# Reworked end of the last layer: final down-projection pairs, the closing RMS norm and the output scaling, across all engines

A Trainium2 kernel in raw Bass, reviewed for correctness before it was run.

## The reference

~~~python
import math
import jax, jax.numpy as jnp
from jax import lax
import numpy as np
D_MODEL = 2048
BATCH = 1
SEQ = 256
DEPTH = 2
DEC_BATCH = 8
DEC_SEQ = 4
PAST_LEN = 2048
PAGE_SIZE = 128
MIX_WIDTH = D_MODEL
SWA_WIDTH = MIX_WIDTH // 2
RET_WIDTH = MIX_WIDTH - SWA_WIDTH
SWA_HEADS = 8
SWA_KV_HEADS = 2
SWA_HEAD_DIM = SWA_WIDTH // SWA_HEADS
WINDOW = 128
BLOCK = WINDOW
RET_HEADS = 4
RET_KEY_DIM = RET_WIDTH // RET_HEADS
RET_VAL_DIM = RET_WIDTH // RET_HEADS
RET_CHUNK = 128
ROPE_BASE = 10000.0
N_BUCKETS = 32
MAX_DISTANCE = 128
EPS = 1e-6
_FF_RAW = -(-8 * D_MODEL // 3)
D_FF = -(-_FF_RAW // 256) * 256
_SEG = (SWA_HEADS * SWA_HEAD_DIM, SWA_KV_HEADS * SWA_HEAD_DIM, SWA_KV_HEADS * SWA_HEAD_DIM,
        RET_HEADS * RET_KEY_DIM, RET_HEADS * RET_KEY_DIM, RET_HEADS * RET_VAL_DIM, RET_WIDTH)
IN_COLS = sum(_SEG)
SPLITS = tuple(int(s) for s in np.cumsum(_SEG)[:-1])
kernel_name = "hymba_swa_sink_retention_decode_step"
def _rmsnorm(x, g):
    xf = x.astype(jnp.float32)
    y = xf * lax.rsqrt(jnp.mean(xf * xf, axis=-1, keepdims=True) + EPS)
    return (y * g.astype(jnp.float32)).astype(x.dtype)
def _t5_bucket(dist):
    n = jnp.maximum(dist, 0)
    max_exact = N_BUCKETS // 2
    nf = jnp.maximum(n, 1).astype(jnp.float32)
    large = max_exact + (jnp.log(nf / max_exact) / math.log(MAX_DISTANCE / max_exact)
                         * (N_BUCKETS - max_exact)).astype(jnp.int32)
    large = jnp.minimum(large, N_BUCKETS - 1)
    return jnp.where(n < max_exact, n, large)
def _rotary(x, pos):
    half = x.shape[-1] // 2
    inv = 1.0 / (ROPE_BASE ** jnp.linspace(0.0, 1.0, half, dtype=jnp.float32))
    ang = pos.astype(jnp.float32)[:, None] * inv[None, :]
    cos = jnp.cos(ang)[None, :, None, :]
    sin = jnp.sin(ang)[None, :, None, :]
    xf = x.astype(jnp.float32)
    x1, x2 = xf[..., :half], xf[..., half:]
    return jnp.concatenate([x1 * cos - x2 * sin, x1 * sin + x2 * cos], axis=-1)
def _log_gamma():
    return jnp.log(1.0 - jnp.exp2(-5.0 - jnp.arange(RET_HEADS, dtype=jnp.float32)))
def _project(xn, w_in, pos):
    B, T, _ = xn.shape
    h = jnp.einsum('btd,dc->btc', xn, w_in)
    q_s, k_s, v_s, q_r, k_r, v_r, g_r = jnp.split(h, SPLITS, axis=-1)
    q_s = q_s.reshape(B, T, SWA_HEADS, SWA_HEAD_DIM)
    k_s = k_s.reshape(B, T, SWA_KV_HEADS, SWA_HEAD_DIM)
    v_s = v_s.reshape(B, T, SWA_KV_HEADS, SWA_HEAD_DIM)
    q_r = _rotary(q_r.reshape(B, T, RET_HEADS, RET_KEY_DIM), pos)
    k_r = _rotary(k_r.reshape(B, T, RET_HEADS, RET_KEY_DIM), pos) * (RET_KEY_DIM ** -0.5)
    v_r = v_r.reshape(B, T, RET_HEADS, RET_VAL_DIM).astype(jnp.float32)
    return q_s, k_s, v_s, q_r, k_r, v_r, g_r
def _swa_attend(q, k, v, q_pos, k_pos, sinks, rel_bias):
    B, NB, Q, H, hd = q.shape
    K = k.shape[2]
    G = H // SWA_KV_HEADS
    qg = q.reshape(B, NB, Q, SWA_KV_HEADS, G, hd)
    s = jnp.einsum('bnqkgd,bnjkd->bnkgqj', qg, k).astype(jnp.float32) * (hd ** -0.5)
    delta = q_pos[:, :, None] - k_pos[:, None, :]
    valid = (delta >= 0) & (delta < WINDOW) & (k_pos[:, None, :] >= 0)
    bias = rel_bias.astype(jnp.float32)[_t5_bucket(delta)]
    bias = bias.transpose(0, 3, 1, 2).reshape(NB, SWA_KV_HEADS, G, Q, K)
    s = jnp.where(valid[None, :, None, None], s + bias[None], -1e30)
    sink = sinks.astype(jnp.float32).reshape(SWA_KV_HEADS, G)[None, None, :, :, None, None]
    m = jnp.maximum(jnp.max(s, axis=-1, keepdims=True), sink)
    p = jnp.exp(s - m)
    p = p / (jnp.sum(p, axis=-1, keepdims=True) + jnp.exp(sink - m))
    o = jnp.einsum('bnkgqj,bnjkd->bnqkgd', p.astype(v.dtype), v)
    return o.reshape(B, NB, Q, H * hd)
def _retention_chunk(state, q, k, v):
    C = q.shape[1]
    lg = _log_gamma()
    idx = jnp.arange(C, dtype=jnp.float32)
    diff = idx[:, None] - idx[None, :]
    dmask = jnp.where(diff[None] >= 0, jnp.exp(jnp.maximum(diff, 0.0)[None] * lg[:, None, None]), 0.0)
    s = jnp.einsum('bnhd,bmhd->bhnm', q, k) * dmask[None]
    o = jnp.einsum('bhnm,bmhv->bnhv', s, v)
    q_decay = jnp.exp((idx[:, None] + 1.0) * lg[None, :])
    o = o + jnp.einsum('bnhd,bhdv->bnhv', q, state) * q_decay[None, :, :, None]
    k_decay = jnp.exp((C - 1.0 - idx)[:, None] * lg[None, :])
    new_state = (jnp.exp(C * lg)[None, :, None, None] * state
                 + jnp.einsum('bmhd,bmhv->bhdv', k * k_decay[None, :, :, None], v))
    return new_state, o
def _retention_prompt(q, k, v):
    B, S, H, dk = q.shape
    dv = v.shape[-1]
    nc = S // RET_CHUNK
    def to_chunks(a):
        return a.reshape(B, nc, RET_CHUNK, H, a.shape[-1]).transpose(1, 0, 2, 3, 4)
    s0 = jnp.zeros((B, H, dk, dv), jnp.float32)
    s_fin, o = lax.scan(lambda st, xs: _retention_chunk(st, *xs), s0,
                        (to_chunks(q), to_chunks(k), to_chunks(v)))
    o = o.transpose(1, 0, 2, 3, 4).reshape(B, S, H, dv)
    return o, s_fin
def _mix_out(x, o_swa, o_ret, g_r, w_o):
    B, T = x.shape[:2]
    o_ret = o_ret * lax.rsqrt(jnp.mean(o_ret * o_ret, axis=-1, keepdims=True) + EPS)
    o_ret = o_ret.reshape(B, T, RET_WIDTH) * jax.nn.silu(g_r.astype(jnp.float32))
    cat = jnp.concatenate([o_swa.astype(x.dtype), o_ret.astype(x.dtype)], axis=-1)
    return x + jnp.einsum('btc,cd->btd', cat, w_o)
def _ffn(x, g, w_gate_up, w_down):
    xn = _rmsnorm(x, g)
    a, b = jnp.split(jnp.einsum('btd,df->btf', xn, w_gate_up), 2, axis=-1)
    return x + jnp.einsum('btf,fd->btd', jax.nn.silu(a) * b, w_down)
def setup_inputs(seed: int = 0) -> dict:
    key = jax.random.key(seed)
    ks = jax.random.split(key, 16)
    f32 = jnp.float32
    kv_shape = (DEPTH, DEC_BATCH, WINDOW, SWA_KV_HEADS, SWA_HEAD_DIM)
    return {
        "x_prompt": jax.random.normal(ks[0], (BATCH, SEQ, D_MODEL), f32),
        "x_sample": jax.random.normal(ks[1], (DEC_BATCH, DEC_SEQ, D_MODEL), f32),
        "cache_k_win": jax.random.normal(ks[2], kv_shape, f32),
        "cache_v_win": jax.random.normal(ks[3], kv_shape, f32),
        "state_ret": 0.5 * jax.random.normal(ks[4], (DEPTH, DEC_BATCH, RET_HEADS, RET_KEY_DIM, RET_VAL_DIM), f32),
        "rel_bias": 0.5 * jax.random.normal(ks[5], (N_BUCKETS, SWA_HEADS), f32),
        "w_in": jax.random.normal(ks[6], (DEPTH, D_MODEL, IN_COLS), f32) * D_MODEL ** -0.5,
        "sinks": 0.5 * jax.random.normal(ks[7], (DEPTH, SWA_HEADS), f32),
        "w_o": jax.random.normal(ks[8], (DEPTH, MIX_WIDTH, D_MODEL), f32) * MIX_WIDTH ** -0.5,
        "norm_mix": 1.0 + 0.05 * jax.random.normal(ks[9], (DEPTH, D_MODEL), f32),
        "norm_ffn": 1.0 + 0.05 * jax.random.normal(ks[10], (DEPTH, D_MODEL), f32),
        "w_gate_up": jax.random.normal(ks[11], (DEPTH, D_MODEL, 2 * D_FF), f32) * D_MODEL ** -0.5,
        "w_down": jax.random.normal(ks[12], (DEPTH, D_FF, D_MODEL), f32) * D_FF ** -0.5,
        "norm_final": 1.0 + 0.05 * jax.random.normal(ks[13], (D_MODEL,), f32),
    }
def reference(x_prompt, x_sample, cache_k_win, cache_v_win, state_ret, rel_bias, w_in, sinks,
              w_o, norm_mix, norm_ffn, w_gate_up, w_down, norm_final):
    B, S, _ = x_prompt.shape
    DB, T, _ = x_sample.shape
    nblk = S // BLOCK
    pos_p = jnp.arange(S, dtype=jnp.int32)
    qpos_p = pos_p.reshape(nblk, BLOCK)
    kpos_p = jnp.concatenate([qpos_p - BLOCK, qpos_p], axis=1)
    pos_s = PAST_LEN + jnp.arange(T, dtype=jnp.int32)
    qpos_s = pos_s[None]
    kpos_s = jnp.concatenate([PAST_LEN - WINDOW + jnp.arange(WINDOW, dtype=jnp.int32), pos_s])[None]
    hp, hs = x_prompt, x_sample
    kp_new, vp_new, rp_new, ks_new, vs_new, rs_new = [], [], [], [], [], []
    for l in range(DEPTH):
        xn = _rmsnorm(hp, norm_mix[l])
        q_s, k_s, v_s, q_r, k_r, v_r, g_r = _project(xn, w_in[l], pos_p)
        kb = k_s.reshape(B, nblk, BLOCK, SWA_KV_HEADS, SWA_HEAD_DIM)
        vb = v_s.reshape(B, nblk, BLOCK, SWA_KV_HEADS, SWA_HEAD_DIM)
        k_band = jnp.concatenate([jnp.concatenate([jnp.zeros_like(kb[:, :1]), kb[:, :-1]], axis=1), kb], axis=2)
        v_band = jnp.concatenate([jnp.concatenate([jnp.zeros_like(vb[:, :1]), vb[:, :-1]], axis=1), vb], axis=2)
        o_swa = _swa_attend(q_s.reshape(B, nblk, BLOCK, SWA_HEADS, SWA_HEAD_DIM), k_band, v_band,
                            qpos_p, kpos_p, sinks[l], rel_bias).reshape(B, S, SWA_WIDTH)
        o_ret, st_p = _retention_prompt(q_r, k_r, v_r)
        hp = _mix_out(hp, o_swa, o_ret, g_r, w_o[l])
        hp = _ffn(hp, norm_ffn[l], w_gate_up[l], w_down[l])
        kp_new.append(k_s[:, S - WINDOW:])
        vp_new.append(v_s[:, S - WINDOW:])
        rp_new.append(st_p.astype(x_prompt.dtype))
        xn = _rmsnorm(hs, norm_mix[l])
        q_s, k_s, v_s, q_r, k_r, v_r, g_r = _project(xn, w_in[l], pos_s)
        k_all = jnp.concatenate([cache_k_win[l].astype(k_s.dtype), k_s], axis=1)
        v_all = jnp.concatenate([cache_v_win[l].astype(v_s.dtype), v_s], axis=1)
        o_swa = _swa_attend(q_s[:, None], k_all[:, None], v_all[:, None], qpos_s, kpos_s,
                            sinks[l], rel_bias).reshape(DB, T, SWA_WIDTH)
        st_s, o_ret = _retention_chunk(state_ret[l].astype(jnp.float32), q_r, k_r, v_r)
        hs = _mix_out(hs, o_swa, o_ret, g_r, w_o[l])
        hs = _ffn(hs, norm_ffn[l], w_gate_up[l], w_down[l])
        ks_new.append(k_all[:, -WINDOW:].astype(cache_k_win.dtype))
        vs_new.append(v_all[:, -WINDOW:].astype(cache_v_win.dtype))
        rs_new.append(st_s.astype(state_ret.dtype))
    y_prompt = _rmsnorm(hp, norm_final)
    y_sample = _rmsnorm(hs, norm_final)
    return (y_prompt, y_sample,
            jnp.stack(kp_new), jnp.stack(vp_new), jnp.stack(rp_new),
            jnp.stack(ks_new), jnp.stack(vs_new), jnp.stack(rs_new))
_drawn_inputs = setup_inputs
def setup_inputs(seed=0):
    import zlib
    import numpy as np
    out = dict(_drawn_inputs(seed))
    spreads = {}
    factors = {'sinks': 6.715}
    for name, (base, spread) in spreads.items():
        noise = np.random.default_rng([zlib.crc32(name.encode()), seed]).standard_normal(out[name].shape)
        drawn = base * np.exp(spread * noise) if base else spread * noise
        out[name] = __import__('jax').numpy.asarray(drawn.astype(out[name].dtype))
    for name, factor in factors.items():
        out[name] = (out[name] * factor).astype(out[name].dtype)
    return out
~~~

## The kernel before

This version passed the check below.

Parts that the change does not touch are left out, as marked.

~~~python
from contextlib import ExitStack
import concourse.bass as bass
from concourse import mybir
F32 = mybir.dt.float32
F32R = mybir.dt.float32r
ACT = mybir.ActivationFunctionType
ALU = mybir.AluOpType
AX = mybir.AxisListType
P = 128
D_MODEL = 2048
DEPTH = 2
NP = 256
DB = 8
DT = 4
NS = DB * DT
T = NP + NS
KT = D_MODEL // P
D_FF = 5632
FT = D_FF // P
HEADS = 8
KV = 2
WIN = 128
RH = 4
EPS = 1e-6
SCALE = float(P) ** -0.5
KSCALE = float(256) ** -0.5
PAIR = 2 * P
IN_K, IN_V, IN_QR, IN_KR, IN_VR, IN_GR = 1024, 1280, 1536, 2560, 3584, 4608
COPIES = P // NS
R_IN, R_O, R_FFN, R_DOWN = 0, 22, 30, 74
ROUNDS = 98
P_IN, P_O, P_FFN, P_DOWN = 0, 22, 30, 74
PAIRS_PER_ACC = 41
FULL = (4, 4, 4, 4)
DOWN_ROUNDS = (FULL, FULL, (4, 4, 2, 2))
CREDIT = 2
LEAD = 3
GLEAD = 6
OWN = 4
XLEN = 3 * P
TABLES = {}
# ... lines 42 to 47 left out
TABLE_COLS = _at
FIRST_COLS = TABLES["cos"][0]
BANK_USES = {
# ... lines 51 to 58 left out
BANK_OF = {n: b for uses in BANK_USES.values() for n, b in uses}
# ... lines 60 to 72 left out
def hybrid_trunk(nc, xT, cache_kT, cache_k, cache_v, state, rel_bias, w_in, sinks, sinksT, w_o, gainsT, w_gate_up,
                 w_down, tables, onehot, yT, new_kp, new_vp, new_rp, new_ks, new_vs, new_rs):
    bias_line = nc.dram_tensor("bias_line", (HEADS, XLEN), F32)
    bias_rows = nc.dram_tensor("bias_rows", (HEADS, P, XLEN), F32)
    with ExitStack() as ctx:
        def sb(name, shape, dt=F32):
            return ctx.enter_context(nc.sbuf_tensor(name, shape, dt))
        def sem(name):
            return ctx.enter_context(nc.semaphore(name))
# ... lines 82 to 150 left out
        ps = ctx.enter_context(nc.psum_tensor("ps", [P, 8, 512], F32))
# ... lines 152 to 232 left out
        waited = sem("waited")
        def multiplied(e, r):
            e.wait_ge(ring_used[3], 2 * r + 3)
        def filled(e, name, layer, group=0):
            e.wait_ge(bank_filled[BANK_OF[name]], use_number(name, layer, group) + 1)
        def free(e, name, layer, group=0):
            e.wait_ge(bank_read[BANK_OF[name]], use_number(name, layer, group) + 1)
        def copied(e, name, layer, group=0):
            e.wait_ge(bank_read[BANK_OF[name]], use_number(name, layer, group) + 2)
        def steady(e):
            e.sem_inc(waited, 1)
# ... lines 244 to 248 left out
        def _(sp):
            sp.dma_start(gains[:], gainsT).then_inc(gains_loaded, 16)
            load_x(sp, 0)
            def load_round(r, w, layer, col, kt0=0, sizes=FULL, chunks=4):
                view = w.rearrange("l (t p) n -> p l t n", p=P)
                kt = kt0
# ... lines 255 to 263 left out
                for n, col in enumerate((IN_K, IN_V)):
                    load_round(r0 + n, w_in, layer, col)
                with sp.Fori(0, 4) as i:
                    load_round(r0 + 2 + i, w_in, layer, i * PAIR)
                with sp.Fori(0, RH) as g:
                    for n, col in enumerate((IN_QR, IN_KR, IN_VR, IN_GR)):
                        load_round(r0 + 6 + g * 4 + n, w_in, layer, g * PAIR + col)
                with sp.Fori(0, 8) as i:
                    load_round(r0 + R_O + i, w_o, layer, i * PAIR)
                with sp.Fori(0, FT // 2) as i:
                    load_round(r0 + R_FFN + i * 2, w_gate_up, layer, i * PAIR)
                    load_round(r0 + R_FFN + i * 2 + 1, w_gate_up, layer, i * PAIR + D_FF)
                with sp.Fori(0, 8) as i:
                    for n, sizes in enumerate(DOWN_ROUNDS):
                        load_round(r0 + R_DOWN + i * 3 + n, w_down, layer, i * PAIR, 16 * n, sizes)
            load_round(DEPTH * ROUNDS, w_in, 0, 0, chunks=2)
        @block.scalar
        def _(act):
            def split(r, j0, j1, sizes=FULL):
                for j in range(j0, j1):
                    s, q, n = j // 2, j % 4, sizes[j // 2] // 2
                    act.wait_ge(raw_loaded[s], r * 16 + 16)
                    act.wait_ge(ring_used[q], 2 * r + j // 4 + 1)
                    nc.scalar.activation(w_hi[q][:, 0:n, :], raw[s][:, n * (j % 2):n * (j % 2) + n, :],
                                         ACT.Copy).then_inc(hi_ready[q], 1)
            def split_on(r, lead=LEAD, next_lead=None):
                split(r, lead, 8)
                split(r + 1, 0, next_lead or lead)
            def pair_hi(t, norm):
                steady(act)
                for c in range(2):
                    ins = nc.scalar.activation(xg_hi[:, bass.ds(t + c, 1), :], x_res[:, bass.ds(t + c, 1), :],
                                               ACT.Copy, scale=gains[:, norm, bass.ds(t + c, 1)])
                ins.then_inc(xg_hi_ready, 1)
            def pair_squares(t, n):
                act.wait_ge(sq_added, n + 1)
                steady(act)
                nc.scalar.activation(pair_tmp[:], x_res[:, bass.ds(t, 2), :], ACT.Square).then_inc(sq_ready, 1)
            def residual_pair(t, norm, n):
                pair_hi(t, norm)
                pair_squares(t, n)
            def rms(name, layer):
                filled(act, name, layer)
                nc.scalar.activation(rstd[:], bank(name, T), ACT.Sqrt, bias=eps,
                                     scale=1.0 / D_MODEL).then_inc(bank_read[BANK_OF[name]], 1)
            def copy_out(dst, name, cols, parts=P, c0=0, done=True):
                ins = nc.scalar.activation(dst, bank(name, cols, parts, c0), ACT.Copy)
                if done:
                    ins.then_inc(bank_read[BANK_OF[name]], 1)
                return ins
            nc.scalar.preload_act_table(ACT.Square)
# ... lines 315 to 326 left out
            act.wait_ge(setup_filled, 1)
            nc.scalar.activation(setup_rows[:, 0:XLEN], ps[0:HEADS, 4, 0:XLEN], ACT.Copy).then_inc(bank_read[4], 1)
            nc.scalar.activation(sink_s[:], ps[:, 5, 0:DEPTH], ACT.Copy).then_inc(bank_read[5], 1)
            act.drain().then_inc(rows_ready, 1)
            for layer in range(DEPTH):
# ... lines 332 to 353 left out
                with act.Fori(0, RH) as g:
# ... lines 355 to 377 left out
                    def normalise(h):
# ... lines 379 to 381 left out
                        nc.scalar.activation(probs[h][:, P:P + NP], probs[h][:, P:P + NP], ACT.Copy,
                                             scale=s[:, 1:2]).then_inc(probs_ready, 1)
                    exponentials(0)
                    split(r + 1, 1, 4)
# ... lines 386 to 429 left out
                    for b in range(2):
                        ins = nc.scalar.activation(kr_tok[:, b, :], bank("kr_tok", PAIR, P, PAIR * b), ACT.Copy,
                                                   scale=table("kdecay")[:, bass.ds(g * 2 + b, 1)])
                    ins.then_inc(bank_read[BANK_OF["kr_tok"]], 1)
                    split(r + 3, 2, 3)
                    filled(act, "kr_copies", layer, g)
                    steady(act)
                    nc.scalar.activation(k_stack[:], bank("kr_copies", PAIR), ACT.Copy,
                                         scale=table("kdecay_s")[:, bass.ds(g, 1)]).then_inc(k_hi_ready, 1)
                    split(r + 3, 3, 5)
                    filled(act, "vr_tok", layer, g)
                    copy_out(vr_tok[:], "vr_tok", 512)
                    filled(act, "vr_copies", layer, g)
                    nc.scalar.activation(v_stack[:], bank("vr_copies", PAIR), ACT.Copy).then_inc(v_hi_ready, 1)
                    split(r + 3, 5, 7)
                    def own_keys(b0, b1):
                        for b in range(b0, b1):
                            if b >= OWN:
                                filled(act, f"st{b - OWN}", layer, g)
                            nc.scalar.activation(k_own[:, b % OWN, :], k_stack[:].bitcast(F32), ACT.Copy,
                                                 scale=table("own_rows")[:, b:b + 1]).then_inc(own_ready, 1)
                    act.wait_ge(k_stacked, done + 1)
                    own_keys(0, OWN)
# ... lines 453 to 468 left out
                    nc.scalar.activation(rot_tmp[:, 0, :], bank("gnorm", T), ACT.Sqrt, bias=eps,
                                         scale=1.0 / PAIR).then_inc(bank_read[BANK_OF["gnorm"]], 1)
                    act.wait_ge(gate_raw, done + 1)
                    nc.scalar.activation(gate[:], gate[:], ACT.Silu).then_inc(gate_ready, 1)
# ... lines 473 to 475 left out
                    nc.scalar.activation(cat_hi[:, bass.ds(g * 2 + HEADS, 2), :], vr[:],
                                         ACT.Copy).then_inc(cat_hi_ready, 1)
                split(r0 + R_O, GLEAD, GLEAD + 1)
                with act.Fori(0, 4) as i:
                    for c in range(2):
                        split_on(r0 + R_O + i * 2 + c, GLEAD + 1)
                        n = layer * 16 + i * 2 + c
                        act.wait_ge(x_new, n + 1)
                        pair_squares(i * 4 + 2 * c, n + 8)
                        pair_hi(i * 4 + 2 * c, layer * 2 + 1)
# ... lines 486 to 489 left out
                nc.scalar.preload_act_table(ACT.Silu)
                def gate_up(i, t_hi, first=False):
                    r = r0 + R_FFN + i * 2
                    n = layer * (FT // 2) + i
                    if not first:
                        split_on(r)
                        split(r + 1, LEAD, 4)
                    act.wait_ge(ffn_gate, n + 1)
                    nc.scalar.activation(pair_tmp[:], pair_tmp[:], ACT.Silu).then_inc(ffn_silu, 1)
                    split(r + 1, GLEAD if first else 4, 8)
                    split(r + 2, 0, LEAD)
                    act.wait_ge(hid_ready32, n + 1)
                    steady(act)
                    nc.scalar.activation(t_hi, pair_tmp[:], ACT.Copy).then_inc(hid_hi_ready, 1)
                gate_up(0, cat_hi[:, 0:2, :], first=True)
                with act.Fori(1, KT // 2) as i:
                    gate_up(i, cat_hi[:, bass.ds(i * 2, 2), :])
                with act.Fori(0, (FT - KT) // 2) as i:
                    gate_up(i + KT // 2, hid_hi[:, bass.ds(i * 2, 2), :])
                split(r0 + R_DOWN, LEAD, LEAD + 1)
                with act.Fori(0, 4) as i:
                    for c in range(2):
                        r = r0 + R_DOWN + i * 6 + 3 * c
                        split(r, LEAD + 1, 8)
                        split(r + 1, 0, 8)
                        split(r + 2, 0, 8, DOWN_ROUNDS[2])
                        split(r + 3, 0, LEAD + 1)
                        n = layer * 16 + 8 + i * 2 + c
                        act.wait_ge(x_new, n + 1)
                        pair_squares(i * 4 + 2 * c, n + 8)
                        pair_hi(i * 4 + 2 * c, layer * 2 + 2)
            rms("rms_mix", DEPTH)
            for i in range(4):
                act.wait_ge(y_ready, 4 * i + 4)
                act.dma_start(yT.rearrange("(t p) n -> p t n", p=P)[:, 4 * i:4 * i + 4, :],
                              x_res[:, 4 * i:4 * i + 4, :]).then_inc(out_stored, 16)
            act.wait_ge(out_stored, 64)
        @block.vector
        def _(dve):
            def split(r, j0, j1, sizes=FULL):
                for j in range(j0, j1):
                    s, q, n = j // 2, j % 4, sizes[j // 2] // 2
                    dve.wait_ge(hi_ready[q], 2 * r + j // 4 + 1)
                    nc.vector.tensor_tensor(w_lo[q][:, 0:n, :], raw[s][:, n * (j % 2):n * (j % 2) + n, :],
                                            w_hi[q][:, 0:n, :].bitcast(F32),
                                            ALU.subtract).then_inc(split_ready[q], 1)
            def split_on(r, lead=LEAD, next_lead=None):
                split(r, lead, 8)
                split(r + 1, 0, next_lead or lead)
            def lo_of_pair(t, norm, n):
                dve.wait_ge(xg_hi_ready, n + 1)
                for c in range(2):
                    ins = nc.vector.scalar_tensor_tensor(
# ... lines 543 to 563 left out
            nc.vector.tensor_tensor(setup_squares[:, 3 * KT // 4:, :], x_res[:, 3 * KT // 4:, :],
                                    x_res[:, 3 * KT // 4:, :], ALU.mult).then_inc(sq_ready, KT // 2)
            dve.wait_ge(consts_loaded, 16)
            for layer in range(DEPTH):
# ... lines 568 to 585 left out
                with dve.Fori(0, RH) as g:
                    done = layer * RH + g
                    r = r0 + 6 + g * 4
                    def scores(h):
# ... lines 590 to 596 left out
                        nc.vector.scalar_tensor_tensor(probs[h][:, P:P + NP], bank(f"s{h}", NP, P, P), SCALE,
                                                       biasT[:, h, :], ALU.mult,
                                                       ALU.add).then_inc(bank_read[BANK_OF[f"s{h}"]], 1)
                        dve.drain()
                        nc.vector.tensor_reduce(s[:, 0:1], probs[h][:, 0:P], AX.X, ALU.max)
                        nc.vector.tensor_reduce(s[:, 1:2], probs[h][:, P:P + NP], AX.X, ALU.max)
                        dve.drain()
                        nc.vector.tensor_scalar(s[:, 2:4], s[:, 0:2], s[:, 10:11], -1.0, ALU.max,
                                                ALU.mult).then_inc(negmax_ready, 1)
                    def invert_sum(h):
                        dve.wait_ge(exp_ready, done * 2 + h + 1)
# ... lines 608 to 610 left out
                        nc.vector.reciprocal(s[:, 0:2], s[:, 8:10]).then_inc(sum_inverted, 1)
                    def rotate(x, a, r, scale, r_split):
                        multiplied(dve, r)
                        nc.vector.scalar_tensor_tensor(rot_tmp[:], acc[a], scale, over_pair(cos_std[:]), ALU.mult,
                                                       ALU.mult)
                        nc.vector.scalar_tensor_tensor(pair_tmp[:], acc[a], scale, over_pair(sin_std[:]), ALU.mult,
                                                       ALU.mult).then_inc(acc_read[a], 1)
                        split(r_split, 3, 4)
                        dve.drain()
                        nc.vector.tensor_tensor(x[:, 0, :], rot_tmp[:, 0, :], pair_tmp[:, 1, :], ALU.subtract)
                        nc.vector.tensor_tensor(x[:, 1, :], pair_tmp[:, 0, :], rot_tmp[:, 1, :], ALU.add)
                    def head_lo(h):
                        dve.wait_ge(cat_hi_ready, done * 4 + h + 1)
                        nc.vector.tensor_tensor(cat_lo[:, bass.ds(g + 4 * h, 1), 0:NP], bank(f"pv{h}", NP).unsqueeze(1),
                                                cat_hi[:, bass.ds(g + 4 * h, 1), 0:NP].bitcast(F32),
                                                ALU.subtract).then_inc(bank_read[BANK_OF[f"pv{h}"]], 1)
                    split(r, GLEAD, 7)
                    scores(0)
# ... lines 629 to 655 left out
                    nc.vector.tensor_scalar(samp_p[:], samp_p[:], stats[:, 22:23], None,
                                            ALU.mult).then_inc(samp_probs, 1)
                    split(r + 2, 0, 1)
                    filled(dve, "pT1", layer, g)
# ... lines 660 to 680 left out
                    for h in range(2):
                        where = [x[:, 4 * h:4 * h + 4, bass.ds(g * 2 * DT + NP, 2 * DT)].rearrange(
                            "p h (b t) -> p b h t", b=2) for x in (cat_lo, cat_hi)]
                        ins = nc.vector.tensor_tensor(
                            where[0], samp_heads(h), where[1].bitcast(F32), ALU.subtract)
                    ins.then_inc(bank_read[BANK_OF["samp_oT"]], 1)
                    dve.sem_inc(group_used, 1)
                    split(r + 3, 0, 2)
                    dve.wait_ge(k_hi_ready, done + 1)
                    for p0 in (NS, 3 * NS):
                        ins = nc.vector.scalar_tensor_tensor(
                            k_stack[p0:p0 + NS, :], bank("kr_copies", PAIR, NS, 0, p0),
                            cst[p0:p0 + NS, bass.ds(g + TABLES["kdecay_s"][0], 1)],
                            k_stack[p0:p0 + NS, :].bitcast(F32), ALU.mult, ALU.subtract)
                    ins.then_inc(bank_read[BANK_OF["kr_copies"]], 1)
                    dve.drain().then_inc(k_stacked, 1)
                    split(r + 3, 2, 3)
# ... lines 698 to 709 left out
                    nc.vector.tensor_tensor(inner, inner, table("fold"),
                                            ALU.add).then_inc(bank_read[BANK_OF["ret_s"]], 1)
                    split(r + 3, 3, 5)
                    dve.wait_ge(v_hi_ready, done + 1)
                    nc.vector.scalar_tensor_tensor(state_o[:], bank("vr_copies", PAIR), table("v_rows"), state_o[:],
                                                   ALU.mult, ALU.add).then_inc(o_stacked, 1)
                    nc.vector.tensor_tensor(v_stack[2 * NS:P, :], bank("vr_copies", PAIR, 2 * NS, 0, 2 * NS),
                                            v_stack[2 * NS:P, :].bitcast(F32),
                                            ALU.subtract).then_inc(bank_read[BANK_OF["vr_copies"]], 1)
                    dve.drain().then_inc(v_stacked, 1)
                    split(r + 3, 5, 7)
                    dve.wait_ge(state_loaded, done * 32 + 32)
                    def update_states(b0, b1):
                        for b in range(b0, b1):
                            filled(dve, f"st{b}", layer, g)
                            s = st[:, 2 * b:2 * b + 2, :]
                            ins = nc.vector.scalar_tensor_tensor(
                                s, s, table("gammaC")[:, bass.ds(g, 1)],
                                bank(f"st{b}", 512).rearrange("p (k n) -> p k n", k=2), ALU.mult,
                                ALU.add)
                            ins.then_inc(bank_read[BANK_OF[f"st{b}"]], 1)
                    update_states(0, 1)
                    split(r + 3, 7, 8)
# ... lines 733 to 743 left out
                    copied(dve, "gnorm", layer, g)
                    nc.vector.reciprocal(rot_tmp[:, 0, :], rot_tmp[:, 0, :])
                    dve.drain()
                    for v in range(2):
                        nc.vector.tensor_tensor(vr[:, v, :], bank(f"o{v}", T), rot_tmp[:, 0, :],
                                                ALU.mult).then_inc(bank_read[BANK_OF[f"o{v}"]], 1)
                    split(r + 4, 4, 5)
                    dve.drain()
                    dve.wait_ge(gate_ready, done + 1)
                    nc.vector.tensor_tensor(vr[:], vr[:], gate[:], ALU.mult).then_inc(mixed_ready, 1)
                    split(r + 4, 5, GLEAD)
                    dve.wait_ge(cat_hi_ready, done * 4 + 4)
                    nc.vector.tensor_tensor(cat_lo[:, bass.ds(g * 2 + HEADS, 2), :], vr[:],
                                            cat_hi[:, bass.ds(g * 2 + HEADS, 2), :].bitcast(F32),
                                            ALU.subtract).then_inc(cat_ready, 1)
                def add_to_residual(a, r, i, c):
                    multiplied(dve, r)
                    xs = x_res[:, bass.ds(i * 4 + 2 * c, 2), :]
                    nc.vector.tensor_tensor(xs, acc[a], xs, ALU.add).then_inc(acc_read[a], 1)
                    dve.drain().then_inc(x_new, 1)
                split(r0 + R_O, GLEAD, GLEAD + 1)
                with dve.Fori(0, 4) as i:
                    for c in range(2):
                        split_on(r0 + R_O + i * 2 + c, GLEAD + 1, GLEAD)
                        add_to_residual(c, r0 + R_O + i * 2 + c, i, c)
                        split(r0 + R_O + i * 2 + c + 1, GLEAD, GLEAD + 1)
                        lo_of_pair(i * 4 + 2 * c, layer * 2 + 1, layer * 16 + i * 2 + c + 8)
                split_on(r0 + R_FFN, GLEAD + 1, GLEAD)
                reciprocal_std("rms_ffn", layer)
                def gate_up(i, t_hi, t_lo, first=False):
                    r = r0 + R_FFN + i * 2
                    n = layer * (FT // 2) + i
                    if not first:
                        split_on(r)
                    evacuate(pair_tmp[:], 0, r).then_inc(acc_read[0], 1)
                    dve.drain().then_inc(ffn_gate, 1)
                    split(r + 1, GLEAD if first else 3, 6)
                    dve.wait_ge(ffn_silu, n + 1)
                    nc.vector.tensor_tensor(pair_tmp[:], pair_tmp[:], over_pair(rstd[:]), ALU.mult)
                    split(r + 1, 6, 8)
                    split(r + 2, 0, 3)
                    multiplied(dve, r + 1)
                    nc.vector.tensor_tensor(pair_tmp[:], acc[1], pair_tmp[:], ALU.mult).then_inc(acc_read[1], 1)
                    dve.drain().then_inc(hid_ready32, 1)
                    dve.wait_ge(hid_hi_ready, n + 1)
                    nc.vector.tensor_tensor(t_lo, pair_tmp[:], t_hi.bitcast(F32), ALU.subtract).then_inc(hid_ready, 1)
                gate_up(0, cat_hi[:, 0:2, :], cat_lo[:, 0:2, :], first=True)
                with dve.Fori(1, KT // 2) as i:
                    gate_up(i, cat_hi[:, bass.ds(i * 2, 2), :], cat_lo[:, bass.ds(i * 2, 2), :])
                with dve.Fori(0, (FT - KT) // 2) as i:
                    gate_up(i + KT // 2, hid_hi[:, bass.ds(i * 2, 2), :], hid_lo[:, bass.ds(i * 2, 2), :])
                split(r0 + R_DOWN, LEAD, LEAD + 1)
                with dve.Fori(0, 4) as i:
                    for c in range(2):
                        r = r0 + R_DOWN + i * 6 + 3 * c
                        split(r, LEAD + 1, 8)
                        split(r + 1, 0, 8)
                        split(r + 2, 0, 8, DOWN_ROUNDS[2])
                        split(r + 3, 0, LEAD)
                        add_to_residual(c, r + 2, i, c)
                        split(r + 3, LEAD, LEAD + 1)
                        lo_of_pair(i * 4 + 2 * c, layer * 2 + 2, layer * 16 + 8 + i * 2 + c + 8)
            reciprocal_std("rms_mix", DEPTH)
            for t in range(KT):
                nc.vector.scalar_tensor_tensor(x_res[:, t, :], x_res[:, t, :], gains[:, 2 * DEPTH, t:t + 1],
                                               rstd[:], ALU.mult, ALU.mult).then_inc(y_ready, 1)
        @block.tensor
        def _(pe):
            def products(r, a, x_hi, x_lo, kt0=0, kt_x=0, j0=0, j1=8, sizes=FULL, kts=KT, ready=None):
                for j in range(j0, j1):
                    s, q, n = j // 2, j % 4, sizes[j // 2] // 2
                    k0 = kt0 + sum(sizes[0:s]) + n * (j % 2)
                    if ready is not None:
                        ready(k0, n)
                    pe.wait_ge(split_ready[q], 2 * r + j // 4 + 1 + CREDIT)
                    for t in range(n):
                        k = k0 + t
                        x = k - kt0 + kt_x
                        for c in range(2):
                            cols = slice(P * c, P * c + P)
                            out = acc[a][:, c, :]
# ... lines 825 to 832 left out
            def acc_free(a, layer, pair):
                pe.wait_ge(acc_read[a], layer * PAIRS_PER_ACC + pair + 1)
            def sum_partitions(name, layer, parts, group=0):
                free(pe, name, layer, group)
                for n, x in enumerate(parts):
                    ins = nc.tensor.matmul(bank(name, T), ones, x, start=(n == 0), stop=(n == len(parts) - 1))
                ins.then_inc(bank_filled[BANK_OF[name]], 1)
            for q in range(4):
                pe.sem_inc(ring_used[q], 1)
# ... lines 842 to 847 left out
            nc.tensor.matmul(ps[:, 5, 0:DEPTH], table("head_rows", HEADS), setup_rows[:, XLEN:XLEN + DEPTH],
                             start=True, stop=True).then_inc(setup_filled, 1)
            for layer in range(DEPTH):
                r0 = layer * ROUNDS
                def in_pair(r, a, n, j0=0, j1=8, first=False):
                    def ready(k0, size):
                        pe.wait_ge(xg_ready, layer * 16 + (k0 + size) // 2)
# ... lines 855 to 858 left out
                in_pair(r0 + 1, 1, 0, 0, 2)
                pe.wait_ge(sq_added, layer * 16 + 8 + 1)
                sum_partitions("rms_mix", layer, [sq_acc[:]])
                in_pair(r0 + 1, 1, 0, 2, 6)
                pe.wait_ge(qkv_ready, layer * 6 + 1)
                free(pe, "k_tok", layer)
                for kv in range(KV):
                    nc.tensor.transpose(bank("k_tok", P, P, P * kv), kT[:, kv, P:NP], ident)
                    ins = nc.tensor.transpose(bank("k_tok", P, NS, PAIR + P * kv), kT[:, kv, NP:T], ident)
                ins.then_inc(bank_filled[BANK_OF["k_tok"]], 1)
                in_pair(r0 + 1, 1, 0, 6, 8)
                in_pair(r0 + 2, 0, 1, 0, 4)
                pe.wait_ge(qkv_ready, layer * 6 + 2)
                free(pe, "v_tok", layer)
                for b in range(2):
                    for kv in range(KV):
                        ins = nc.tensor.transpose(bank("v_tok", P, P, PAIR * b + P * kv), vr[:, kv, P * b:P * b + P],
                                                  ident)
                ins.then_inc(bank_filled[BANK_OF["v_tok"]], 1)
                in_pair(r0 + 2, 0, 1, 4, 6)
                free(pe, "v_tok_s", layer)
                for kv in range(KV):
                    ins = nc.tensor.transpose(bank("v_tok_s", P, NS, P * kv), vr[:, kv, NP:T], ident)
                ins.then_inc(bank_filled[BANK_OF["v_tok_s"]], 1)
                in_pair(r0 + 2, 0, 1, 6, 8)
                for n in range(1, 4):
                    in_pair(r0 + 2 + n, n % 2, 1 + n // 2)
                with pe.Fori(0, RH) as g:
# ... lines 887 to 891 left out
                    def is_filled(ins, name):
                        ins.then_inc(bank_filled[BANK_OF[name]], 1)
                    def scores(h):
                        fill(f"s{h}")
# ... lines 896 to 1064 left out
                products(r0 + R_FFN + 1, 1, xg_hi, xg_lo, j1=2)
                pe.wait_ge(sq_added, layer * 16 + 16 + 1)
                sum_partitions("rms_ffn", layer, [sq_acc[:]])
                products(r0 + R_FFN + 1, 1, xg_hi, xg_lo, j0=2)
                with pe.Fori(1, FT // 2) as i:
                    for c in range(2):
                        acc_free(c, layer, i + P_FFN // 2)
                        products(r0 + R_FFN + i * 2 + c, c, xg_hi, xg_lo)
                def hid_wait(k0, size):
                    pe.wait_ge(hid_ready, layer * (FT // 2) + (k0 + size + 1) // 2)
                with pe.Fori(0, 4) as i:
                    for c in range(2):
                        acc_free(c, layer, i + P_DOWN // 2)
                        r = r0 + R_DOWN + i * 6 + 3 * c
                        products(r, c, cat_hi, cat_lo, kts=FT, ready=hid_wait)
                        products(r + 1, c, hid_hi, hid_lo, 16, 0, kts=FT, ready=hid_wait)
                        products(r + 2, c, hid_hi, hid_lo, 32, 16, sizes=DOWN_ROUNDS[2], kts=FT, ready=hid_wait)
                pe.sem_inc(down_done, 1)
            pe.wait_ge(sq_added, DEPTH * 16 + 8 + 1)
            sum_partitions("rms_mix", DEPTH, [sq_acc[:]])
        @block.gpsimd
        def _(pool):
            st_tiles = st[:].rearrange("p (b k) v -> p b k v", b=DB)
            def add_squares(n):
                pool.wait_ge(sq_ready, n + 1)
                nc.gpsimd.tensor_tensor(sq_acc[:], sq_acc[:], pair_tmp[:, 0, :], ALU.add)
                pool.drain()
                nc.gpsimd.tensor_tensor(sq_acc[:], sq_acc[:], pair_tmp[:, 1, :], ALU.add)
                pool.drain().then_inc(sq_added, 1)
            pool.dma_start(setup_hot[:, 0:XLEN], onehot).then_inc(setup_loaded, 16)
            pool.dma_start(setup_hot[0:32, XLEN:XLEN + HEADS], rel_bias).then_inc(setup_loaded, 16)
            with nc.allow_non_contiguous_dma(reason="16 sinks"):
                pool.dma_start(setup_rows[:, XLEN:XLEN + DEPTH], sinksT).then_inc(setup_loaded, 16)
            pool.dma_start(sink_p[:], sinks.rearrange("(o l) h -> o l h", o=1).to_broadcast([P, DEPTH, HEADS])
                           ).then_inc(bias_s_loaded, 16)
# ... lines 1100 to 1102 left out
            for i in range(4):
# ... lines 1104 to 1107 left out
                else:
                    pool.wait_ge(sq_ready, KT // 2)
                pool.drain()
                if i > 0:
# ... lines 1112 to 1115 left out
            nc.gpsimd.tensor_tensor(sq_acc[:], first[:, 0, :], first[:, 1, :], ALU.add)
            pool.drain().then_inc(sq_added, KT // 2)
            pool.wait_ge(rows_ready, 1)
            pool.dma_start(bass.AP(bias_line, 0, [[XLEN, HEADS], [1, XLEN]]), setup_rows[:, 0:XLEN]
# ... lines 1120 to 1124 left out
            def shifted(head, col, dims):
                return bass.AP(bias_rows, head * (P * XLEN) + (P - 1 + col), dims)
            for strip in range(4):
                for b in range(2):
                    rows = slice(32 * strip + 16 * b, 32 * strip + 16 * b + 16)
                    heads = 4 * (strip // 2)
                    pool.dma_start(bias_s[rows, 0:P], shifted(heads, 0, [[P * XLEN, 4], [XLEN - 1, DT], [1, P]])
                                   ).then_inc(bias_s_loaded, 16)
                    pool.dma_start(bias_s[rows, P:P + DT], shifted(heads, P, [[P * XLEN, 4], [XLEN - 1, DT], [1, DT]])
                                   ).then_inc(bias_s_loaded, 16)
            pool.wait_ge(bias_s_loaded, 16 + 16 * 16)
            pool.wait_ge(consts_loaded, 16)
            own = table("own").rearrange("p (n t) -> p n t", t=DT)
            nc.gpsimd.tensor_tensor(own, own, bias_s[:, P:P + DT].unsqueeze(1).to_broadcast([P, 4 * DB, DT]), ALU.add)
            pool.drain()
            with pool.Fori(0, DEPTH) as layer:
                pool.wait_ge(down_done, layer + 1)
                pool.wait_ge(tok_ready, layer * 2 + 1)
                steady(pool)
                rows = new_ks[bass.ds(layer, 1)].rearrange("l b w k d -> (l b) w (k d)")
                vrows = new_vs[bass.ds(layer, 1)].rearrange("l b w k d -> (l b) w (k d)")
                pool.dma_start(new_kp[bass.ds(layer, 1)].rearrange("l o w k d -> (l o w) (k d)"),
                               kp_tok).then_inc(tok_stored, 16)
                for b in range(DB):
                    pool.dma_start(rows[b, WIN - DT:WIN, :], ks_tok[DT * b:DT * b + DT, :]).then_inc(tok_stored, 16)
                pool.wait_ge(tok_ready, layer * 2 + 2)
                steady(pool)
                pool.dma_start(new_vp[bass.ds(layer, 1)].rearrange("l o w k d -> (l o w) (k d)"),
                               v_tok[:, 1, :]).then_inc(tok_stored, 16)
                for b in range(DB):
                    pool.dma_start(vrows[b, WIN - DT:WIN, :], v_tok_s[DT * b:DT * b + DT, :]).then_inc(tok_stored, 16)
                pool.wait_ge(tok_stored, layer * 32 * (1 + DB) + 32 * (1 + DB))
                pool.sem_inc(tok_left, 1)
                def load_group(g):
# ... lines 1159 to 1164 left out
                    pool.dma_start(vc[:], cache_v[bass.ds(layer, 1), bass.ds(g * 2, 2)].rearrange(
                        "l b w k d -> w (l b) (k d)")).then_inc(group_loaded, 16)
                def move_states(g, last=False):
                    done = layer * RH + g
                    def head_rows(states, k):
# ... lines 1170 to 1189 left out
                    pool.wait_ge(state_stored, done * 32 + 32)
                    steady(pool)
                load_group(0)
                with pool.Fori(0, RH - 1) as g:
                    move_states(g)
                move_states(RH - 1, last=True)
                pool.sem_inc(mixer_left, 1)
                for part in range(2):
                    if part == 0:
                        copied(pool, "rms_mix", layer)
                    else:
                        copied(pool, "rms_ffn", layer)
                    steady(pool)
                    nc.gpsimd.memset(sq_acc[:], 0.0)
                    pool.drain()
                    with pool.Fori(0, KT // 2) as i:
                        add_squares(layer * 16 + 8 * part + 8 + i)
                        if part == 0:
                            for w_new, w_old in ((new_ks, cache_k), (new_vs, cache_v)):
                                pool.dma_start(
                                    w_new[bass.ds(layer, 1), bass.ds(i, 1), 0:WIN - DT].rearrange(
                                        "l b w k d -> w (l b) (k d)"),
                                    w_old[bass.ds(layer, 1), bass.ds(i, 1), DT:WIN].rearrange(
                                        "l b w k d -> w (l b) (k d)")).then_inc(window_moved, 16)
            pool.wait_ge(window_moved, DEPTH * DB * 32)
def shape_tables():
    import numpy as np
    f = np.float32
    cst = np.zeros((P, TABLE_COLS), f)
    def put(name, value, parts=P):
        a, b = TABLES[name]
# ... lines 1221 to 1229 left out
    pos = np.concatenate([np.arange(NP), np.tile(2048 + np.arange(DT), DB)]).astype(f)
# ... lines 1231 to 1264 left out
def kernel(x_prompt, x_sample, cache_k_win, cache_v_win, state_ret, rel_bias, w_in, sinks, w_o, norm_mix,
# ... lines 1266 to 1287 left out
    aps = [nc.dram_tensor(k, v.shape, mybir.dt.from_np(v.dtype), kind="ExternalInput").ap() for k, v in ins.items()]
    aps += [nc.dram_tensor(k, shape, F32, kind="ExternalOutput").ap() for k, shape in outs.items()]
# ... lines 1290 to 1295 left out
~~~

## The change

The change shortens the tail after the last weight round. In the last layer the ACT engine applies the final-norm gain to each residual pair in place as it finishes, so DVE is left with four wide multiplies by the reciprocal deviation. The last pair is peeled: its two tiles are added, squared and summed separately, with PE accumulating `sq_acc` and both halves of `pair_tmp` directly instead of going through GpSimd. The dummy weight load beyond the last round disappears, the Sqrt table is loaded early, and GpSimd's layer loop is unrolled so its last trip can be one shorter.

~~~diff
--- before.py
+++ after.py
@@ -275,9 +275,8 @@
                     load_round(r0 + R_FFN + i * 2 + 1, w_gate_up, layer, i * PAIR + D_FF)
                 with sp.Fori(0, 8) as i:
                     for n, sizes in enumerate(DOWN_ROUNDS):
                         load_round(r0 + R_DOWN + i * 3 + n, w_down, layer, i * PAIR, 16 * n, sizes)
-            load_round(DEPTH * ROUNDS, w_in, 0, 0, chunks=2)
         @block.scalar
         def _(act):
             def split(r, j0, j1, sizes=FULL):
                 for j in range(j0, j1):
@@ -506,22 +505,46 @@
                     gate_up(i, cat_hi[:, bass.ds(i * 2, 2), :])
                 with act.Fori(0, (FT - KT) // 2) as i:
                     gate_up(i + KT // 2, hid_hi[:, bass.ds(i * 2, 2), :])
                 split(r0 + R_DOWN, LEAD, LEAD + 1)
-                with act.Fori(0, 4) as i:
+                last = layer == DEPTH - 1
+                def down_pair(i, c, ends=False):
+                    r = r0 + R_DOWN + i * 6 + 3 * c
+                    t = i * 4 + 2 * c
+                    split(r, LEAD + 1, 8)
+                    split(r + 1, 0, 8)
+                    split(r + 2, 0, 8, DOWN_ROUNDS[2])
+                    if not ends:
+                        split(r + 3, 0, LEAD + 1)
+                    n = layer * 16 + 8 + i * 2 + c
+                    if ends:
+                        act.wait_ge(sq_added, n + 8 + 1)
+                        for k in range(2):
+                            act.wait_ge(x_new, n + 1 + k)
+                            nc.scalar.activation(pair_tmp[:, k, :], x_res[:, t + k, :],
+                                                 ACT.Square).then_inc(sq_ready, 1)
+                    else:
+                        act.wait_ge(x_new, n + 1)
+                        pair_squares(t, n + 8)
+                    if last:
+                        act.drain()
+                        for k in range(2):
+                            ins = nc.scalar.activation(x_res[:, bass.ds(t + k, 1), :], x_res[:, bass.ds(t + k, 1), :],
+                                                       ACT.Copy, scale=gains[:, 2 * DEPTH, bass.ds(t + k, 1)])
+                        ins.then_inc(xg_hi_ready, 1)
+                    else:
+                        pair_hi(t, layer * 2 + 2)
+                if last:
+                    nc.scalar.preload_act_table(ACT.Sqrt)
+                with act.Fori(0, 3 if last else 4) as i:
                     for c in range(2):
-                        r = r0 + R_DOWN + i * 6 + 3 * c
-                        split(r, LEAD + 1, 8)
-                        split(r + 1, 0, 8)
-                        split(r + 2, 0, 8, DOWN_ROUNDS[2])
-                        split(r + 3, 0, LEAD + 1)
-                        n = layer * 16 + 8 + i * 2 + c
-                        act.wait_ge(x_new, n + 1)
-                        pair_squares(i * 4 + 2 * c, n + 8)
-                        pair_hi(i * 4 + 2 * c, layer * 2 + 2)
+                        down_pair(i, c)
+                if last:
+                    down_pair(3, 0)
+                    down_pair(3, 1, ends=True)
             rms("rms_mix", DEPTH)
             for i in range(4):
-                act.wait_ge(y_ready, 4 * i + 4)
+                act.wait_ge(y_ready, i + 1)
                 act.dma_start(yT.rearrange("(t p) n -> p t n", p=P)[:, 4 * i:4 * i + 4, :],
                               x_res[:, 4 * i:4 * i + 4, :]).then_inc(out_stored, 16)
             act.wait_ge(out_stored, 64)
         @block.vector
@@ -755,8 +778,13 @@
                     dve.wait_ge(cat_hi_ready, done * 4 + 4)
                     nc.vector.tensor_tensor(cat_lo[:, bass.ds(g * 2 + HEADS, 2), :], vr[:],
                                             cat_hi[:, bass.ds(g * 2 + HEADS, 2), :].bitcast(F32),
                                             ALU.subtract).then_inc(cat_ready, 1)
+                def add_last_to_residual(a, r, t):
+                    multiplied(dve, r)
+                    for k in range(2):
+                        nc.vector.tensor_tensor(x_res[:, t + k, :], acc[a][:, k, :], x_res[:, t + k, :], ALU.add)
+                        dve.drain().then_inc(x_new, 1)
                 def add_to_residual(a, r, i, c):
                     multiplied(dve, r)
                     xs = x_res[:, bass.ds(i * 4 + 2 * c, 2), :]
                     nc.vector.tensor_tensor(xs, acc[a], xs, ALU.add).then_inc(acc_read[a], 1)
@@ -792,22 +820,34 @@
                     gate_up(i, cat_hi[:, bass.ds(i * 2, 2), :], cat_lo[:, bass.ds(i * 2, 2), :])
                 with dve.Fori(0, (FT - KT) // 2) as i:
                     gate_up(i + KT // 2, hid_hi[:, bass.ds(i * 2, 2), :], hid_lo[:, bass.ds(i * 2, 2), :])
                 split(r0 + R_DOWN, LEAD, LEAD + 1)
-                with dve.Fori(0, 4) as i:
+                last = layer == DEPTH - 1
+                def down_pair(i, c, ends=False):
+                    r = r0 + R_DOWN + i * 6 + 3 * c
+                    split(r, LEAD + 1, 8)
+                    split(r + 1, 0, 8)
+                    split(r + 2, 0, 8, DOWN_ROUNDS[2])
+                    if ends:
+                        add_last_to_residual(c, r + 2, i * 4 + 2 * c)
+                        return
+                    split(r + 3, 0, LEAD)
+                    add_to_residual(c, r + 2, i, c)
+                    split(r + 3, LEAD, LEAD + 1)
+                    if not last:
+                        lo_of_pair(i * 4 + 2 * c, layer * 2 + 2, layer * 16 + 8 + i * 2 + c + 8)
+                with dve.Fori(0, 3 if last else 4) as i:
                     for c in range(2):
-                        r = r0 + R_DOWN + i * 6 + 3 * c
-                        split(r, LEAD + 1, 8)
-                        split(r + 1, 0, 8)
-                        split(r + 2, 0, 8, DOWN_ROUNDS[2])
-                        split(r + 3, 0, LEAD)
-                        add_to_residual(c, r + 2, i, c)
-                        split(r + 3, LEAD, LEAD + 1)
-                        lo_of_pair(i * 4 + 2 * c, layer * 2 + 2, layer * 16 + 8 + i * 2 + c + 8)
+                        down_pair(i, c)
+                if last:
+                    down_pair(3, 0)
+                    down_pair(3, 1, ends=True)
             reciprocal_std("rms_mix", DEPTH)
-            for t in range(KT):
-                nc.vector.scalar_tensor_tensor(x_res[:, t, :], x_res[:, t, :], gains[:, 2 * DEPTH, t:t + 1],
-                                               rstd[:], ALU.mult, ALU.mult).then_inc(y_ready, 1)
+            dve.wait_ge(xg_hi_ready, DEPTH * 16 + 8)
+            for i in range(4):
+                y = x_res[:, 4 * i:4 * i + 4, :]
+                nc.vector.tensor_tensor(y, y, rstd[:].unsqueeze(1).to_broadcast([P, 4, T]),
+                                        ALU.mult).then_inc(y_ready, 1)
         @block.tensor
         def _(pe):
             def products(r, a, x_hi, x_lo, kt0=0, kt_x=0, j0=0, j1=8, sizes=FULL, kts=KT, ready=None):
                 for j in range(j0, j1):
@@ -1079,10 +1119,15 @@
                         products(r, c, cat_hi, cat_lo, kts=FT, ready=hid_wait)
                         products(r + 1, c, hid_hi, hid_lo, 16, 0, kts=FT, ready=hid_wait)
                         products(r + 2, c, hid_hi, hid_lo, 32, 16, sizes=DOWN_ROUNDS[2], kts=FT, ready=hid_wait)
                 pe.sem_inc(down_done, 1)
-            pe.wait_ge(sq_added, DEPTH * 16 + 8 + 1)
-            sum_partitions("rms_mix", DEPTH, [sq_acc[:]])
+            pe.wait_ge(sq_added, DEPTH * 16 + 8)
+            free(pe, "rms_mix", DEPTH)
+            nc.tensor.matmul(bank("rms_mix", T), ones, sq_acc[:], start=True, stop=False)
+            for k in range(2):
+                pe.wait_ge(sq_ready, DEPTH * 16 + 8 + k)
+                ins = nc.tensor.matmul(bank("rms_mix", T), ones, pair_tmp[:, k, :], start=False, stop=(k == 1))
+            ins.then_inc(bank_filled[BANK_OF["rms_mix"]], 1)
         @block.gpsimd
         def _(pool):
             st_tiles = st[:].rearrange("p (b k) v -> p b k v", b=DB)
             def add_squares(n):
@@ -1136,9 +1181,9 @@
             pool.wait_ge(consts_loaded, 16)
             own = table("own").rearrange("p (n t) -> p n t", t=DT)
             nc.gpsimd.tensor_tensor(own, own, bias_s[:, P:P + DT].unsqueeze(1).to_broadcast([P, 4 * DB, DT]), ALU.add)
             pool.drain()
-            with pool.Fori(0, DEPTH) as layer:
+            for layer in range(DEPTH):
                 pool.wait_ge(down_done, layer + 1)
                 pool.wait_ge(tok_ready, layer * 2 + 1)
                 steady(pool)
                 rows = new_ks[bass.ds(layer, 1)].rearrange("l b w k d -> (l b) w (k d)")
@@ -1201,9 +1246,9 @@
                         copied(pool, "rms_ffn", layer)
                     steady(pool)
                     nc.gpsimd.memset(sq_acc[:], 0.0)
                     pool.drain()
-                    with pool.Fori(0, KT // 2) as i:
+                    with pool.Fori(0, KT // 2 - (part == 1 and layer == DEPTH - 1)) as i:
                         add_squares(layer * 16 + 8 * part + 8 + i)
                         if part == 0:
                             for w_new, w_old in ((new_ks, cache_k), (new_vs, cache_v)):
                                 pool.dma_start(
~~~

## The check

The check is the build for the chip, then a run in the instruction-level simulator with its race detector on. The run must end, and the outputs must be finite and agree with the reference within bounds. The ways it can end:

A. it passes
B. a data race: two accesses to the same memory (SBUF, PSUM or DRAM) that nothing orders, a PSUM bank conflict among them
C. a semaphore race: a wait that different increments can meet, or an increment or clear that is not ordered with a wait and can change what the wait sees
D. deadlock or hang: instructions wait on each other for ever, whether the build finds the cycle, the simulator stops, or the run times out
E. NaN or inf turns up in an output or on the way
F. wrong values: finite, but they differ from the reference by more than the check allows
G. a read of memory that was never written or still holds another tile's data, or an access out of bounds
H. the build refuses the kernel: no space, an operand or instruction that the hardware rules do not allow, or a check of the builder such as low-precision accumulation
I. the chip stops the program with an error

## The review, before the run

The riskiest part is the set of running counts, because one pair now takes a different route.

**`sq_added`.** PE's first wait, `layer * 16 + 8 + 1`, shows the base is 1 plus eight setup pairs. Pair n is squared only after `sq_added >= n + 1`. In the last down phase the pairs are 32 to 39, and GpSimd now runs `KT // 2 - (part == 1 and layer == DEPTH - 1)` = 7 trips, pairs 32 to 38, ending at 40. The peeled ACT step has n = 31 and waits `n + 8 + 1` = 40. PE waits `DEPTH * 16 + 8` = 40. Nothing waits for 41 any more. GpSimd does not write `sq_acc` after 40, so PE's read is ordered by the drain that increments.

**`sq_ready`.** It stands at 39 after pair 38. The two peeled Squares make it 40 and 41. PE waits `DEPTH * 16 + 8 + k`, which is 40 and 41. GpSimd's last wait is 39, so it cannot consume the peeled increments.

**`pair_tmp`.** ACT overwrites it only after `sq_added` 40, when GpSimd has finished reading pair 38. PE reads each half after its own Square completes, and nothing writes it later.

**`x_new`.** It is 31 after `down_pair(3, 0)`. `add_last_to_residual` increments after a drain for each tile, to 32 and 33. ACT waits `n + 1 + k` = 32 and 33.

**`xg_hi_ready`.** Eight setup pairs plus 16 per layer give 40. The last layer still increments once per pair, six in the loop and two peeled. DVE waits `DEPTH * 16 + 8` = 40 before touching `x_res`. The increment is on the second Copy only, the same pattern as `pair_hi`.

**`x_res` in place.** Square reads it, `act.drain()` follows, then Copy rewrites it with the gain. DVE's add is earlier by `x_new`. `lo_of_pair`, the other reader, is skipped when `last`. `y_ready` now counts four increments, and ACT waits `i + 1` before storing the matching four tiles.

**Weight ring.** The highest round is 98 + 74 + 23 = 195. The peeled step omits `split(r + 3, ...)` on both ACT and DVE, so round 196 is never consumed and its load can go. Rounds 193 to 195 are still fully split: j 0 to 3 by `down_pair(3, 0)`, the rest by the peeled call. The old extra splits reached only 393 less credit, while PE's last wait is 394, so the credit must already be an initial increment. PE does not rely on the removed splits.

**`acc_read`.** The last read no longer increments. PE's largest wait on accumulator 1 is 41 + 40 + 1 = 82, met by the 81 earlier reads plus the base of 1.

**PSUM.** PE's norm group is in order after all products and guarded by `free(pe, "rms_mix", DEPTH)`. Start, middle and stop flags form one group, with one `bank_filled` increment as before. DVE may read `acc[1]` at that time; each accumulator half needs its own bank (288 of 512 columns), apart from the named banks. The PSUM page's collision rule is by bank and quadrant, so separate banks are safe.

**Deadlock.** PE's last product leads to the DVE add, ACT Square, PE sums, ACT Sqrt and DVE multiply. Pair 38 is already queued independently, so there is no cycle.

**Build.** Integer arguments to `bass.ds` were already used by `load_group(0)` and `move_states(RH - 1)`. The broadcast of `rstd` follows the existing `unsqueeze(1).to_broadcast` form. `pair_tmp` is plain F32, used beside `sq_acc` without a bitcast. The dynamic Copies in the loop have no wait directly before them, so the missing `steady(act)` is harmless.

**Numerics.** The product is still x times gain times the reciprocal deviation, in that order. The sum of squares only changes its order of addition.

The least trusted place is GpSimd's unrolled layer loop, because part of its body is not shown and now receives integer `layer` values, including 0. The visible waits all add a positive base, so a refusal there looks unlikely.

A 88%, B 4%, C 1%, D 2%, E 0.5%, F 1.5%, G 0.5%, H 2%, I 0.5%

Forecast: A

## The result

The version passed the check. It also gave the right result on a Trainium2 chip.

## An earlier try

An earlier version of this change failed with a data race:

~~~text
RaceCondition: Single-core race (core 0)
WRITE(x_res) without proper synchronization with prior op READ(x_res) which is Activation instruction #1960, but this WRITE is only synchronized with Activation instructions through #1958.
Prior Instruction I-3039 : ACT Activation out=[dt.float32@pair_tmp_set:[[576, 128], [1, 576]]] in=[dt.float32@x_res_set:R[Activation_tmp_3037][[4608, 128], [1, 576]], 0, 1, 0] func=ActivationFunctionType.Square  update:S[sq_ready]++1
Current Instruction I-3046 : ACT Activation out=[dt.float32@x_res_set:R[Activation_tmp_3037][[4608, 128], [1, 288]]] in=[dt.float32@x_res_set:R[Activation_tmp_3037][[4608, 128], [1, 288]], 0, dt.float32@gains_set:R[Activation_tmp_3044][[80, 128], [1, 1]], 0] func=ActivationFunctionType.Copy 
~~~

From that version to this one:

~~~diff
--- before.py
+++ after.py
@@ -520,18 +520,19 @@
                         act.wait_ge(sq_added, n + 8 + 1)
                         for k in range(2):
                             act.wait_ge(x_new, n + 1 + k)
                             nc.scalar.activation(pair_tmp[:, k, :], x_res[:, t + k, :],
                                                  ACT.Square).then_inc(sq_ready, 1)
                     else:
                         act.wait_ge(x_new, n + 1)
                         pair_squares(t, n + 8)
                     if last:
+                        act.drain()
                         for k in range(2):
                             ins = nc.scalar.activation(x_res[:, bass.ds(t + k, 1), :], x_res[:, bass.ds(t + k, 1), :],
                                                        ACT.Copy, scale=gains[:, 2 * DEPTH, bass.ds(t + k, 1)])
                         ins.then_inc(xg_hi_ready, 1)
                     else:
                         pair_hi(t, layer * 2 + 2)
                 if last:
                     nc.scalar.preload_act_table(ACT.Sqrt)
                 with act.Fori(0, 3 if last else 4) as i:
~~~

## Which parts matter

Each of these was run through the same check:

- the change without its part at lines 510 to 523 (from `with act.Fori(0, 4) as i:`) of the kernel before: deadlocked ("DeadlockException: Deadlock detected! / simulate(): machine quiescent with 14 timeline(s) still parked — deadlock: /   core 0 I-11539: parked on DeviceAcquire { device: Engine { engine: PE, component: WAIT_STAGE }, role: OTHER, parts: DeviceParts { mask: 65535, mode: 0 } }")
- the change without its part at lines 796 to 809 (from `with dve.Fori(0, 4) as i:`) of the kernel before: deadlocked ("DeadlockException: Deadlock detected! / simulate(): machine quiescent with 18 timeline(s) still parked — deadlock: /   core 0 I-11662: parked on DeviceAcquire { device: Engine { engine: PE, component: WAIT_STAGE }, role: OTHER, parts: DeviceParts { mask: 65535, mode: 0 } }")
- the change without its part at lines 1083 to 1084 (from `pe.wait_ge(sq_added, DEPTH * 16 + 8 + 1)`) of the kernel before: deadlocked ("DeadlockException: Deadlock detected! / simulate(): machine quiescent with 7 timeline(s) still parked — deadlock: /   core 0 I-11676: parked on SemWait { wait: SyncWait { sync_type: semaphore, id: 136, ant_name: Some("sq_added"), wait_mode: sem_ge_imm, wait_value: Some(41), wait_reg: None }, receive_overhead_ns: 12 }")

## Why

**The in-place gain on ACT.** For the last layer, the old `pair_hi` read `x_res` and wrote `xg_hi`. The new code writes the scaled pair back into `x_res`, which the Square just before it reads.

The earlier try differs from this version by one line, `act.drain()`, and failed with a race. The tool names the Copy's WRITE(x_res) against the Square's READ, and says the write is "only synchronized with Activation instructions through #1958" while the Square is #1960. Both run on ACT, so issue order alone did not satisfy the detector. The pair-wide Square with a register-held start matches the looped `down_pair`, not the peeled call with its single-tile Squares. The drain between Square and Copy settles it.

**The count of squares.** By PE's first wait, `layer * 16 + 8 + 1`, `sq_added` holds 1 besides the eight setup pairs; the line that adds the 1 is not shown. GpSimd's `pool.Fori(0, KT // 2 - (part == 1 and layer == DEPTH - 1))` makes seven trips in the last down phase, so the count ends at 40. PE now waits for `DEPTH * 16 + 8` = 40.

With PE's old wait and closing sum put back, the run deadlocked. On PE, the wait for 41 stands before the closing sum. On GpSimd, the add that would have raised the count to 41 is no longer issued. The tool names `sq_added` and `wait_value: Some(41)`.

The peeled pair reaches PE through `sq_ready` instead, at 40 and 41. Had GpSimd kept its eighth trip, its wait would also have been met at `sq_ready` 40, and its adds into `sq_acc` would not have been ordered with PE's read of it (not run).

**The removed load beyond round 195.** The last peeled call has `r` = 98 + 74 + 21 = 193, so its `r + 3` is 196. That round is no longer loaded, so ACT and DVE must both skip its split.

- ACT part left out: by the code, ACT's split of round 196 waits for `raw_loaded` 196·16 + 16 = 3152 and stands before the last pair's Square. SP's increments for that round are gone. PE's wait on `sq_ready` follows its products and depends on that Square.
- DVE part left out: by the code, DVE's split of round 196 waits for `hi_ready[0]` = 393 and stands before the add that raises `x_new`. ACT's new code has no split of 196, so the count ends at 392, and ACT's own next need is that `x_new`.

Both runs deadlocked. Their printed lines show only PE parked on WAIT_STAGE, so the semaphores named here come from the code, not the tool.

**PE does not need round 196.** PE's last wait on `split_ready` is 2·195 + 1 + 1 + 2 = 394, and DVE supplies 392, so the base must be at least 2. The old down loop shows that it is. There DVE runs `split(r + 3, 0, LEAD)` with `LEAD = 3`, which leaves q = 3 untouched, and then waits in `add_to_residual` for round r + 2 to be multiplied. PE's last q = 3 wait in that round is 2(r + 2) + 4, against 2(r + 2) + 2 splits. With a smaller base, the old loop would have stopped.

**The final multiply.** `dve.wait_ge(xg_hi_ready, DEPTH * 16 + 8)` waits for 40: eight setup pairs and 32 later ones. With 39, the wait would no longer cover the last pair's Copies (not run).

**Left open.** No run isolates the `y_ready`, `x_new` or `xg_hi_ready` counts. They rest on the arithmetic and on the pass. Nothing shown measures the time saved.

## On a chip

This version gave the right result on a Trainium2 chip, though how many runs that covers is not shown. Nothing printed shows whether the simulator checks the table set: Square and Copy now run after `preload_act_table(ACT.Sqrt)`, and the Trainium skill's page "ScalarE: Activation LUTs" says a function missing from the active set writes wrong values without a fault, though the compiler normally places the load that prevents this, so the chip result counts there. Whether the chip would misread `x_res` without `act.drain()` was not run.

## The review in hindsight

The forecast was right. The step that decided it is "Square reads it, `act.drain()` follows, then Copy rewrites it with the gain." The earlier try failed at exactly that place, without the drain. The `sq_added` count of 40 and the omitted split of round 196 were also worked out correctly, and the three deadlocks fit them.

One real flaw is in the weight ring. The review says the old splits "reached only 393 less credit, while PE's last wait is 394, so the credit must already be an initial increment." That arithmetic shows a base of at least 1. After the removal DVE reaches only 392, so a base of at least 2 is needed, and with a base of 1 PE would have hung. The proof was in the printed DVE loop: `split(r + 3, 0, LEAD)` leaves q = 3 behind, and `add_to_residual(c, r + 2, i, c)` then waits for PE, which can finish that round only with a base of at least 2.

The review also named GpSimd's unrolled loop as the least trusted place. The in-place write on ACT, which the earlier try shows to be fragile, deserved that mark more.

## What to carry to other kernels

When a result moves from its own buffer to an in-place write, look for the last readers of the buffer now overwritten, those on the same engine included, and for the drain or wait that orders each of them before the write; the race here was between two consecutive steps of one engine. When a loop's last trip is peeled or dropped, recompute every final semaphore value on each engine that waits for it, since one old wait of 41 against a count of 40 was a deadlock. When a dummy load past the end is removed, remove every consumer of it, and check that the remaining increments plus the starting credit still reach the last wait.
